# A change to a kernel

A Trainium2 kernel in raw Bass for eight cores. Each change is traced through the code before it is run; then its result is given, and at the end why.

## The inputs

From the reference program:

~~~python
D_MODEL = 1024
BATCH = 8
SEQ = 8192
DEPTH = 1
EPS = 1e-6
D_FF = 2816
A_WIDTH = 1024
A_GROUPS = 8
A_GROUP_DIM = A_WIDTH // A_GROUPS
A_CHUNK = 128
B_HEADS = 4
B_KEY_DIM = D_MODEL // 2
B_VAL_DIM = D_MODEL
B_HEAD_K = B_KEY_DIM // B_HEADS
B_HEAD_V = B_VAL_DIM // B_HEADS
B_GATE_RANK = 16
B_GATE_TAU = 16.0
B_CHUNK = 64
IN_SIZES = (A_WIDTH, A_WIDTH,
            B_KEY_DIM, B_KEY_DIM,
            B_VAL_DIM, B_VAL_DIM,
            B_GATE_RANK,
            2 * D_MODEL)
D_IN = sum(IN_SIZES)
kernel_name = "hybrid_gmlp_gla_macaron_block"
def setup_inputs(seed: int = 0) -> dict:
    key = jax.random.key(seed)
    ks = iter(jax.random.split(key, 32))
    L = DEPTH
    def w(shape, fan_in):
        return jax.random.normal(next(ks), shape, jnp.float32) * fan_in ** -0.5
    def gain(shape):
        return 1.0 + 0.1 * jax.random.normal(next(ks), shape, jnp.float32)
    def small(shape, scale):
        return scale * jax.random.normal(next(ks), shape, jnp.float32)
    return {
        "x": jax.random.normal(next(ks), (BATCH, SEQ, D_MODEL), jnp.float32),
        "ffn1_norm": gain((L, D_MODEL)),
        "ffn1_w_in": w((L, D_MODEL, 2 * D_FF), D_MODEL),
        "ffn1_w_out": w((L, D_FF, D_MODEL), D_FF),
        "mix_norm": gain((L, D_MODEL)),
        "w_in": w((L, D_MODEL, D_IN), D_MODEL),
        "b_gate": small((L, 2 * D_MODEL), 0.1),
        "a_ln_gain": gain((L, A_WIDTH)),
        "a_ln_bias": small((L, A_WIDTH), 0.02),
        "a_w_s": w((L, A_GROUPS, A_CHUNK, A_CHUNK), A_CHUNK),
        "a_b_s": gain((L, A_GROUPS, A_CHUNK)),
        "b_w_alpha": w((L, B_GATE_RANK, B_KEY_DIM), B_GATE_RANK),
        "b_b_alpha": small((L, B_KEY_DIM), 0.5),
        "b_head_norm": gain((L, B_HEADS, B_HEAD_V)),
        "w_proj_a": w((L, A_WIDTH, D_MODEL), A_WIDTH),
        "w_proj_b": w((L, B_VAL_DIM, D_MODEL), B_VAL_DIM),
        "w_o": w((L, D_MODEL, D_MODEL), D_MODEL),
        "ffn2_norm": gain((L, D_MODEL)),
        "ffn2_w_in": w((L, D_MODEL, 2 * D_FF), D_MODEL),
        "ffn2_w_out": w((L, D_FF, D_MODEL), D_FF),
        "final_norm": gain((D_MODEL,)),
    }
~~~

## The kernel

This version passes the check below. Parts that the changes do not touch are left out, as marked.

~~~python
import numpy as np
from contextlib import ExitStack
import concourse.bass as bass
import concourse.mybir as mybir
from concourse.bass_utils import run_bass_kernel_spmd
F32 = mybir.dt.float32
BF16 = mybir.dt.bfloat16
AF = mybir.ActivationFunctionType
ALU = mybir.AluOpType
AX = mybir.AxisListType
D = 1024
DFF = 2816
NF = DFF // 128
T = 512
SEQ = 8192
EPS = 1e-6
QSCALE = 128 ** -0.5
NRING = 4
PAD = 128
C_U, C_VA, C_Q, C_K, C_VB, C_R, C_ALR, C_G = 0, 1024, 2048, 2560, 3072, 4096, 5120, 5136
MW_NAMES = ["k", "q", "vb0", "vb1", "va0", "va1", "r0", "r1", "u0", "u1",
            "g0", "p0", "g1", "p1", "g2", "p2", "g3", "p3", "wo0", "wo1"]
MW = {n: i for i, n in enumerate(MW_NAMES)}
TAB_SET = {"exp": "natural_log_exp_and_others", "silu": "silu_and_others", "gelu": "gelu_and_others"}
SHARED = {
# ... lines 26 to 31 stand in the diff
    "s_decay": ("dec_exp", "dec_ln", "e1", "e2"),
    "s_norm": ("sq0", "ln0", "rstd0", "end_square", "end_ln", "end_rstd"),
    "p_pow": ("rs_mean", "rs_pow", "var_eps", "ln_pow", "ss_pow"),
    "t_first": ("in_a", "in_b", "row_a", "sum0", "ws_sum"),
    "t_decay": ("alr_mm", "dec_mm"),
    "t_end": ("end_mm", "end_sum"),
    "t_attn": ("sc_mm", "kv_mm", "o_mm", "kt_mm", "ogt_mm"),
    "t_gate": ("g_mm", "pa_mm", "pb_mm"),
}
SEMAPHORE = {name: group for group, names in SHARED.items() for name in names}
class Signals:
    def __init__(self, nc, es, known):
        self.nc, self.es, self.known = nc, es, known
        self.sems, self.count, self.found = {}, {}, {}
    def sem(self, name):
        if name not in self.sems:
            self.sems[name] = self.es.enter_context(self.nc.semaphore(name))
            self.count[name] = 0
        return self.sems[name]
    def up(self, name, *key):
        group = SEMAPHORE.get(name, name)
        s = self.sem(group)
        self.count[group] += 1
        self.found[(name,) + key] = (group, self.count[group])
        return s, 1
    def dma(self, name, *key):
        s = self.sem(name)
        self.count[name] += 16
# ... lines 60 to 63 left out
    def at(self, name, *key):
        if self.known is None:
            return self.sem("counting"), 1
        name, value = self.known[(name,) + key]
        return self.sem(name), value
    def put(self, key, what):
        self.found[key] = what
    def get(self, *key):
        return 0 if self.known is None else self.known[key]
def write_program(nc, es, S, n_pass):
# ... lines 74 to 88 left out
    bs_d = dram_in("bs_bc", (128, 1024))
    hg_d = dram_in("hg_bc", (128, 1024))
    wal_d = dram_in("wal4", (128, 512))
    umask_d = dram_in("umask", (128, 128))
    y_d = nc.dram_tensor("y", [n_pass, 4, 128, 2 * T], F32, kind="ExternalOutput").ap()
    w_scr = {k: nc.dram_tensor("s_" + k, [v.shape[0], 128, v.shape[2] + PAD], BF16, kind="Internal").ap()
             for k, v in w_src.items()}
    def sb(name, shape, dt):
        return es.enter_context(nc.sbuf_tensor("sb_" + name, list(shape), dt))
    X = [sb(f"x{i}", (128, 8, T), F32) for i in range(3)]
    H = [sb(f"h{i}", (128, 8, T), BF16) for i in range(2)]
    Bt = sb("Bt", (128, NF, T), BF16)
    uT = sb("uT", (128, 8, T), BF16)
    mt = sb("mt", (128, 8, T), BF16)
    vbm = sb("vbm", (128, 8, 512), BF16)
    ogT = sb("ogT", (128, 4, 8, 128), BF16)
    kptm = sb("kptm", (128, 4, 4, 128), BF16)
    EE = sb("EE", (128, 8192), BF16)
    ring = sb("ring", (128, NRING, 4096), BF16)
    ta = sb("ta", (128, 4, T), F32)
    tq = sb("tq", (128, 2, T), F32)
    acc = sb("acc", (128, T), F32)
    rstd = sb("rstd", (128, T), F32)
    tabA = sb("tabA", (128, 8, 128), F32)
    Tst = sb("Tst", (128, 4, 256), F32)
    hgB = sb("hgB", (128, 1024), F32)
    WsTm = sb("WsTm", (128, 8, 128), BF16)
# ... lines 116 to 121 stand in the diff
    smask = sb("smask", (128, T), BF16)
    cols = sb("cols", (128, 96), F32)
    small = sb("small", (128, 176), F32)
    rq = sb("rq", (128, 80), F32)
    ps = [es.enter_context(nc.psum_tensor(f"ps{b}", [128, 512], F32)) for b in range(8)]
    CN = {"F1": 0, "MX": 8, "F2": 16, "FIN": 24}
    CN_BG, CN_LG, CN_LB, CN_BA = 32, 64, 72, 80
    eps_c = cols[:, 60:61]
    one_c = cols[:, 61:62]
    bgh = small[:, 0:16]
    negh = small[:, 16:32]
    dcol = small[:, 32:48]
    nba = small[:, 48:52]
    def bn6(s):
        return small[:, 56 + 24 * s:68 + 24 * s]
    def mv(s):
        return small[:, 68 + 24 * s:70 + 24 * s]
    def ss(s):
        return small[:, 72 + 24 * s:76 + 24 * s]
    Gf = Bt[:].rearrange("p c n -> p (c n)").bitcast(F32)
    EEf = EE[:].bitcast(F32)
    def Gv(s, half):
        return Gf[:, s * 1024 + half * 512:s * 1024 + half * 512 + 512]
    def G2(s):
        return Gf[:, s * 1024:s * 1024 + 1024]
    def E1(h):
        return EEf[:, 1024 * h:1024 * h + 512]
# ... lines 149 to 162 left out
    def tok(s):
        return slice(s * 128, (s + 1) * 128)
# ... lines 165 to 173 left out
    rs0 = [rstd[:], Tst[:, 0:2, :].rearrange("p h n -> p (h n)"), Tst[:, 2:4, :].rearrange("p h n -> p (h n)")]
# ... lines 175 to 198 left out
    def tensor_program(e):
        held = [None] * 8
        turn = [0]
        def bank(mm, key, freed):
            b = turn[0] % 8
            turn[0] += 1
            if held[b]:
                e.wait_ge(*S.at(*held[b]))
            held[b] = freed
            S.put(("bank", mm) + key, b)
            return b
# ... lines 210 to 219 left out
        def col(i):
            return slice(i * 128, i * 128 + 128)
# ... lines 222 to 242 left out
        def in_unit(blk, j):
            u = ("F1A", "f1i", j)
            W = weights(u) if j > 1 else wview(u, 8, 512)
            if j == 0:
                e.wait_ge(*S.at("raw_h", blk, 7))
            for jj in range(2):
                c = 2 * j + jj
                b = bank("in_a", (blk, c), ("in_scaled", blk, c))
                rows(ps[b][:], W, col(jj), lambda kc: Hx[blk][:, kc, :]).then_inc(*S.up("in_a", blk, c))
                b = bank("in_b", (blk, c), ("in_gated", blk, c))
                rows(ps[b][:], W, col(2 + jj), lambda kc: Hx[blk][:, kc, :]).then_inc(*S.up("in_b", blk, c))
            unit_done(u, "in_b", blk, 2 * j + 1)
        def row_a(m, blk):
            u = ("F1A", "f1o", m)
            W = weights(u)
            b = bank("row_a", (blk, m), ("row_a_out", blk, m))
            for kc in range(NF):
                if m == 0 and kc in (0, 14, 18, 20, 21):
                    e.wait_ge(*S.at("in_gated", blk, {0: 13, 14: 17, 18: 19, 20: 20, 21: 21}[kc]))
                ins = e.matmul(ps[b][:], W[:, kc, :], hid[blk][kc], start=kc == 0, stop=kc == NF - 1)
            ins.then_inc(*S.up("row_a", blk, m))
            unit_done(u, "row_a", blk, m)
        def ws_sums(part):
            for half in range(2):
                if part == 0:
                    wsb.append(bank("ws_sum", (half,), ("tabA",)))
                e.wait_ge(*S.at("ws_part", part))
                ins = e.matmul(ps[wsb[half]][:], ones_b[:], hi_st[:, half * 512:half * 512 + 512],
# ... lines 271 to 287 stand in the diff
            e.wait_ge(*S.at("q_dec", p, 3))
            for h in range(4):
                ins = e.matmul(ps[b][:, col(h)], kp(h)[:, tok(s)], qo(h)[:, tok(s)])
            ins.then_inc(*S.up("sc_mm", p, s))
        def k_transposed(p, s):
            b = bank("kt_mm", (p, s), ("kt", p, s))
            e.wait_ge(*S.at("k_dec", p, 3))
            if p == 0:
                e.wait_ge(*S.at("ident"))
            for h in range(4):
                ins = e.transpose(ps[b][:].bitcast(BF16)[:, 128 * h:128 * h + 128], kp(h)[:, tok(s)], ident[:])
            ins.then_inc(*S.up("kt_mm", p, s))
        def o_transposed(p, s):
            b = bank("ogt_mm", (p, s), ("og_t", p, s))
            e.wait_ge(*S.at("og", p, s, 3))
            for g in range(8):
                ins = e.transpose(ps[b][:].bitcast(BF16)[:, 128 * g:128 * g + 128], og(s % 2)[:, 128 * g:128 * g + 128],
                                  ident[:])
            ins.then_inc(*S.up("ogt_mm", p, s))
        def kv(p, s):
            e.wait_ge(*S.at("kt", p, s))
            for hp in range(2):
                b = bank("kv_mm", (p, s, hp), ("t_new", p, s, 2 * hp + 1))
                e.wait_ge(*S.at("vb", p, s, hp))
                for h in (2 * hp, 2 * hp + 1):
                    o = (h % 2) * 256
                    ins = e.matmul(ps[b][:, o:o + 256], kptm[:, h, s, :], vbm[:, 2 * s + hp, o:o + 256])
                ins.then_inc(*S.up("kv_mm", p, s, hp))
# ... lines 316 to 336 left out
        def mixer(p, hi):
# ... lines 338 to 385 left out
                rows(ps[b][:], W, col(m % 4), lambda kc: H[hi][:, kc, :]).then_inc(*S.up("u_mm", p, m))
                unit_done(u, "u_mm", p, m)
                if m == 1:
                    o_transposed(p, 3)
            for m in range(8):
                j, jj = divmod(m, 2)
                ug, up_ = (p, "mw", MW[f"g{j}"]), (p, "mw", MW[f"p{j}"])
                W = weights(ug)
                for br in range(2):
                    b = bank("g_mm", (p, m, br), ("g_tanh", p, m, br))
                    rows(ps[b][:], W, col(2 * br + jj), lambda kc: H[hi][:, kc, :]).then_inc(*S.up("g_mm", p, m, br))
                unit_done(ug, "g_mm", p, m, 1)
                W = weights(up_)
                b = bank("pa_mm", (p, m), ("pa", p, m))
                for kc in range(8):
                    if m == 0 and kc in (0, 4, 6, 7):
                        e.wait_ge(*S.at("u", p, {0: 3, 4: 5, 6: 6, 7: 7}[kc]))
                    ins = e.matmul(ps[b][:], W[:, kc, col(jj)], uT[:, kc, :], start=kc == 0, stop=kc == 7)
                ins.then_inc(*S.up("pa_mm", p, m))
                b = bank("pb_mm", (p, m), ("pb", p, m))
                if m == 0:
                    for s in range(4):
                        e.wait_ge(*S.at("og_t", p, s))
                rows(ps[b][:], W, col(2 + jj), lambda kc: ogT[:, :, kc, :]).then_inc(*S.up("pb_mm", p, m))
                unit_done(up_, "pb_mm", p, m)
                if p == 0 and 3 <= m:
                    decay(1, 1, m - 3)
# ... lines 413 to 420 stand in the diff
                W = weights(u)
                b = bank("wo_mm", (p, m), ("x_mix", p, m))
                for kc in range(8):
                    if m == 0 and kc in (0, 6, 7) or m == 1 and kc == 0:
                        e.wait_ge(*S.at("merged", p, {0: 5, 6: 6, 7: 7}[kc]))
                    ins = e.matmul(ps[b][:], W[:, kc, col(m % 4)], mt[:, kc, :], start=kc == 0, stop=kc == 7)
                ins.then_inc(*S.up("wo_mm", p, m))
                unit_done(u, "wo_mm", p, m)
        def ffn_in(f, blk, hi, tag, kind, cs):
            for c in cs:
                j, jj = divmod(c, 2)
                u = (tag, kind, j)
                W = weights(u)
                if c == 0:
                    e.wait_ge(*S.at("norm_h", f, blk, 7))
                b = bank("fa_mm", (f, blk, c), ("silu", f, blk, c))
                rows(ps[b][:], W, col(jj), lambda kc: H[hi][:, kc, :]).then_inc(*S.up("fa_mm", f, blk, c))
                b = bank("fb_mm", (f, blk, c), ("gated", f, blk, c))
                rows(ps[b][:], W, col(2 + jj), lambda kc: H[hi][:, kc, :]).then_inc(*S.up("fb_mm", f, blk, c))
                unit_done(u, "fb_mm", f, blk, c)
        def ffn_row(f, blk, tag, kind, m):
            u = (tag, kind, m)
            W = weights(u)
            b = bank("row_mm", (f, blk, m), ("x_ffn", f, blk, m))
            for kc in range(NF):
                if m == 0 and kc in (0, 14, 18, 20, 21):
                    e.wait_ge(*S.at("gated", f, blk, {0: 13, 14: 17, 18: 19, 20: 20, 21: 21}[kc]))
# ... lines 448 to 450 left out
        def ffn_out(f, blk, tag, kind, dec=None):
            for m in range(8):
                ffn_row(f, blk, tag, kind, m)
                if dec and 1 <= m <= 5:
                    decay(dec[0], dec[1], m - 1)
        e.wait_ge(*S.at("zero"))
        zb = bank("zero_mm", (), None)
        for _ in range(8):
            e.matmul(ps[zb][:], ring[:, 3, 0:128], ring[:, 3, 0:512])
        sums = bank("sum0", (), ("rstd0",))
        first_unit(0, 0)
        first_unit(1, 0)
        first_unit(0, 1)
        wsb = []
        for blk, j in [(1, 1), (0, 2), (2, 0), (2, 1), (1, 2), (2, 2)]:
            in_unit(blk, j)
        for j in range(3, 11):
            for blk in range(3):
                in_unit(blk, j)
        for m in range(6):
            for blk in range(3):
                row_a(m, blk)
            if 2 <= m <= 4:
                ws_sums(m - 2)
        row_a(6, 0)
        row_a(7, 0)
        row_a(6, 1)
# ... lines 478 to 488 stand in the diff
            if p == 0:
                mix_out(0)
                hp = 1
            elif p == 1:
                ffn_in("F2", 0, 1 - hp, p, "f2i", range(1))
                mix_out(1)
                ffn_in("F2", 0, 1 - hp, p, "f2i", range(1, NF))
                ffn_out("F2", 0, p, "f2o", (2, hp))
            elif p < LAST:
                ffn_in("F1", p + 1, 1 - hp, p, "f1i", range(1))
                mix_out(p)
                ffn_in("F1", p + 1, 1 - hp, p, "f1i", range(1, NF))
                ffn_out("F1", p + 1, p, "f1o")
                ffn_in("F2", p - 1, hp, p, "f2i", range(NF))
                ffn_out("F2", p - 1, p, "f2o", (p + 1, 1 - hp))
                hp = 1 - hp
            else:
                ffn_in("F2", p - 1, 1 - hp, p, "f2i", range(1))
                mix_out(p)
                ffn_in("F2", p - 1, 1 - hp, p, "f2i", range(1, NF))
                ffn_out("F2", p - 1, p, "f2o")
                ffn_in("F2", p, hp, "END", "f2i", range(NF))
                for m in range(4):
                    ffn_row("F2", p, "END", "f2o", m)
                for half in range(2):
                    tk = slice(half * 256, half * 256 + 256)
                    for m in range(4, 8):
# ... lines 516 to 518 left out
                        rows(ps[b][:, 0:256], W, slice(0, 128), lambda kc: Bt[:, kc, tk], NF).then_inc(
# ... lines 520 to 522 left out
                    e.matmul(ps[b][:, 0:256], ones_b[:], tq[:, half, :].bitcast(BF16)[:, 0:256]).then_inc(
                        *S.up("end_sum", half))
    def scalar_program(e):
# ... lines 526 to 541 left out
        def square(kind, blk, c, ready):
# ... lines 543 to 552 left out
            e.activation(out=tq[:, c % 2, :], in_=x[:, c, :], func=AF.Square).then_inc(
                *S.up("square", kind, blk, c))
        def silu_a(blk, c):
            tables("silu")
            i = S.get("tp", blk, c)
            e.wait_ge(*S.at("in_scaled", blk, c))
            e.activation(out=ta[:, i, :], in_=ta[:, i, :], func=AF.Silu).then_inc(*S.up("in_silu", blk, c))
        def decay_head(blk, h):
            t = temp("dec", (blk, h), ("scan", blk, h))
            tables("exp")
            e.wait_ge(*S.at("dec_mm", blk, h))
            e.activation(out=t, in_=ps[S.get("bank", "dec_mm", blk, h)][:], func=AF.Exp, scale=-1.0,
                         bias=nba[:, h:h + 1]).then_inc(*S.up("dec_exp", blk, h))
            e.wait_ge(*S.at("dec_exp", blk, h))
            e.activation(out=t, in_=t, func=AF.Ln, bias=one_c).then_inc(*S.up("dec_ln", blk, h))
        def decay_exp(blk, h):
            tables("exp")
            e.wait_ge(*S.at("scan", blk, h))
            e.activation(out=E1(h), in_=E2(h), func=AF.Exp, scale=-1.0 / 16.0).then_inc(*S.up("e1", blk, h))
            e.wait_ge(*S.at("e1", blk, h))
            e.activation(out=E2(h), in_=E2(h), func=AF.Exp, scale=1.0 / 16.0).then_inc(*S.up("e2", blk, h))
        def vb(p, s, half):
            e.wait_ge(*S.at("vb_mm", p, s, half))
            e.copy(out=vbm[:, 2 * s + half, :], in_=ps[S.get("bank", "vb_mm", p, s, half)][:]).then_inc(
                *S.up("vb", p, s, half))
        def k_copy(p, s):
            e.wait_ge(*S.at("kt_mm", p, s))
            e.copy(out=kptm[:, :, s, :], in_=ps[S.get("bank", "kt_mm", p, s)][:].bitcast(BF16)[:, 0:512].rearrange(
                "p (h n) -> p h n", h=4)).then_inc(*S.up("kt", p, s))
        def o_copy(p, s):
            e.wait_ge(*S.at("ogt_mm", p, s))
            e.copy(out=ogT[:, s, :, :], in_=ps[S.get("bank", "ogt_mm", p, s)][:].bitcast(BF16).rearrange(
                "p (g n) -> p g n", g=8)).then_inc(*S.up("og_t", p, s))
        def state(p, s):
            for h in range(4):
                e.wait_ge(*S.at("t_new", p, s, h))
                e.activation(out=Sbf(s + 1)[:, 256 * h:256 * h + 256], in_=Tst[:, h, :], func=AF.Copy,
                             scale=dcol[:, 4 * h + s:4 * h + s + 1]).then_inc(*S.up("sbf", p, s + 1, h))
        def va(p, s, half):
            tables("gelu")
            e.wait_ge(*S.at("va_mm", p, s, half))
            e.activation(out=Gv(s, half), in_=ps[S.get("bank", "va_mm", p, s, half)][:], func=AF.Gelu).then_inc(
                *S.up("va", p, s, half))
        def o_squares(p, s):
            for hp in range(2):
                e.wait_ge(*S.at("o_mm", p, s, hp))
                for h in (2 * hp, 2 * hp + 1):
                    t = temp("o_sq", (p, s, h), ("o_sq", p, s, h))
                    e.activation(out=t[:, 0:256], in_=ps[S.get("bank", "o_mm", p, s, hp)][:, (h % 2) * 256:(h % 2) * 256 + 256],
                                 func=AF.Square, accum_out=ss(s)[:, h:h + 1]).then_inc(*S.up("o_sq", p, s, h))
        def r_tanh(p, s, half):
# ... lines 604 to 606 left out
            e.activation(out=t, in_=ps[S.get("bank", "r_mm", p, s, half)][:], func=AF.Tanh, scale=0.5).then_inc(
                *S.up("r_tanh", p, s, half))
        def u_gelu(p, m):
# ... lines 610 to 612 left out
            e.activation(out=t, in_=ps[S.get("bank", "u_mm", p, m)][:], func=AF.Gelu).then_inc(*S.up("u_gelu", p, m))
        def g_tanh(p, m, br):
# ... lines 615 to 617 left out
            e.activation(out=t, in_=ps[S.get("bank", "g_mm", p, m, br)][:], func=AF.Tanh,
                         bias=bgh[:, 8 * br + m:8 * br + m + 1], scale=0.5).then_inc(*S.up("g_tanh", p, m, br))
        def silu(f, blk, c):
# ... lines 621 to 623 left out
            e.activation(out=t, in_=ps[S.get("bank", "fa_mm", f, blk, c)][:], func=AF.Silu).then_inc(
                *S.up("silu", f, blk, c))
        def norm_squares(kind, blk):
            for c in range(8):
                if kind == "F1":
                    ready = (f"x{buf(blk)}{c // 2}", blk)
                elif kind == "MX":
                    ready = ("row_a_out", blk, c) if blk < 3 else ("x_ffn", "F1", blk, c)
                elif kind == "F2":
# ... lines 633 to 645 left out
        e.activation(out=rstd[:], in_=ps[S.get("bank", "sum0")][:], func=AF.Ln, bias=eps_c, scale=1.0 / D).then_inc(
# ... lines 647 to 663 left out
        for blk, j in [(1, 1), (0, 2), (2, 0), (2, 1), (1, 2), (2, 2)] + \
# ... lines 665 to 670 left out
        for h in range(4):
            decay_head(0, h)
            decay_exp(0, h)
        for p in range(n_pass):
# ... lines 675 to 680 left out
            else:
                e.wait_ge(*S.at("t_zero"))
            e.wait_ge(*S.at("q_dec", p, 0))
            e.copy(out=Sbf(0), in_=Tst[:].rearrange("p h n -> p (h n)")).then_inc(*S.up("sbf", p, 0, 3))
# ... lines 685 to 688 left out
            vb(p, 1, 0)
            vb(p, 1, 1)
            k_copy(p, 2)
            k_copy(p, 3)
            state(p, 0)
            vb(p, 2, 0)
            vb(p, 2, 1)
            state(p, 1)
            vb(p, 3, 0)
            vb(p, 3, 1)
            state(p, 2)
            for s in range(4):
                va(p, s, 0)
                va(p, s, 1)
            for s in range(4):
                o_squares(p, s)
                r_tanh(p, s, 0)
                r_tanh(p, s, 1)
                if s > 0:
                    o_copy(p, s - 1)
            if p >= 2:
                fill = norm_squares("F1", p + 1) if not last else norm_squares("F2", p - 1)
            for m in range(8):
                u_gelu(p, m)
                if m == 1:
                    o_copy(p, 3)
                next(fill, None)
            for m in range(8):
                g_tanh(p, m, 0)
                g_tanh(p, m, 1)
                if p == 0 and m >= 5:
                    decay_head(1, m - 5)
                    decay_exp(1, m - 5)
            if p == 0:
                decay_head(1, 3)
                decay_exp(1, 3)
                continue
            if p == 1:
                silu("F2", 0, 0)
                for c in range(1, NF):
                    silu("F2", 0, c)
                    if c == 1:
                        fill = norm_squares("MX", 2)
                    next(fill, None)
                    next(fill, None)
                nxt = 2
            elif not last:
                fill = norm_squares("F2", p - 1)
                for c in range(NF):
                    silu("F1", p + 1, c)
                    if c > 0:
                        next(fill, None)
                        next(fill, None)
                for _ in norm_squares("MX", p + 1):
                    pass
                for c in range(NF):
                    silu("F2", p - 1, c)
                nxt = p + 1
            else:
                fill = norm_squares("F2", p)
                silu("F2", p - 1, 0)
                for c in range(1, NF):
                    silu("F2", p - 1, c)
                    next(fill, None)
                    next(fill, None)
                for _ in norm_squares("FIN", p - 1):
# ... lines 755 to 760 left out
            for h in range(4):
                decay_head(nxt, h)
                decay_exp(nxt, h)
# ... lines 764 to 769 left out
        for half in range(2):
            tk = slice(half * 256, half * 256 + 256)
# ... lines 772 to 777 left out
            e.activation(out=rstd[:, tk], in_=ps[S.get("bank", "end_sum", half)][:, 0:256], func=AF.Ln, bias=eps_c,
# ... lines 779 to 781 left out
    def vector_program(e):
# ... lines 783 to 791 left out
        def sq_add(kind, blk, c):
# ... lines 793 to 795 left out
            e.tensor_tensor(out=acc[:], in0=acc[:], in1=tq[:, c % 2, :], op=ALU.add).then_inc(
                *S.up("sq_add", kind, blk, c))
        def sums_to_pool(kind, blk, t):
# ... lines 799 to 804 left out
            e.tensor_reduce(out=R[:, 0:16], in_=t.rearrange("p (t n) -> p t n", t=16), axis=AX.X,
                            op=ALU.add).then_inc(*S.up("rs_part", n))
# ... lines 807 to 811 left out
            e.tensor_reduce(out=rq[0:32, 64:80], in_=R[0:32, :].rearrange("p (q t) -> p t q", q=4), axis=AX.X,
                            op=ALU.add).then_inc(*S.up("rs_sum", kind, blk))
# ... lines 814 to 821 left out
        def norm(kind, blk, hi=None):
# ... lines 823 to 840 left out
            e.wait_ge(*S.at(*arrived))
            e.tensor_scalar(out=Hx[blk][:, c, :], in0=X[blk][:, c, :], scalar1=cols[:, c:c + 1], scalar2=None,
                            op0=ALU.mult).then_inc(*S.up("raw_h", blk, c))
        def cast_piece(j, c):
            e.wait_ge(*S.at(f"wf{c}", j))
            e.tensor_copy(out=ring[:, j, 512 * c:512 * c + 512], in_=EEf[:, 512 * c:512 * c + 512]).then_inc(
                *S.up("w_cast", j, c))
        def in_scale(blk, c):
            i = tp[0] % 4
            tp[0] += 1
            S.put(("tp", blk, c), i)
            e.wait_ge(*S.at("in_a", blk, c))
            e.tensor_tensor(out=ta[:, i, :], in0=ps[S.get("bank", "in_a", blk, c)][:], in1=rs0[blk],
                            op=ALU.mult).then_inc(*S.up("in_scaled", blk, c))
        def in_gate(blk, c):
            e.wait_ge(*S.at("in_silu", blk, c))
            e.wait_ge(*S.at("in_b", blk, c))
            e.tensor_tensor(out=hid[blk][c], in0=ps[S.get("bank", "in_b", blk, c)][:],
                            in1=ta[:, S.get("tp", blk, c), :], op=ALU.mult).then_inc(*S.up("in_gated", blk, c))
        def row_a(m, blk):
            i = tp[0] % 4
            tp[0] += 1
            e.wait_ge(*S.at("row_a", blk, m))
            e.tensor_tensor(out=ta[:, i, :], in0=ps[S.get("bank", "row_a", blk, m)][:], in1=rs0[blk],
                            op=ALU.mult).then_inc(*S.up("row_a_scaled", blk, m))
            e.wait_ge(*S.at("row_a_scaled", blk, m))
            e.scalar_tensor_tensor(out=X[blk][:, m, :], in0=ta[:, i, :], scalar=0.5, in1=X[blk][:, m, :],
# ... lines 868 to 874 stand in the diff
                                 op0=ALU.mult, op1=ALU.add).then_inc(*S.up("scan", blk, h))
        def chunk_decay(blk, h):
            e.wait_ge(*S.at("e1", blk, h))
            e.tensor_copy(out=dcol[:, 4 * h:4 * h + 4],
                          in_=E1(h).rearrange("p (s n) -> p s n", s=4)[:, :, 127]).then_inc(*S.up("dcol", blk, h))
        def x_row(done, mm, mmkey, dst):
            e.wait_ge(*S.at(mm, *mmkey))
            e.scalar_tensor_tensor(out=dst, in0=ps[S.get("bank", mm, *mmkey)][:], scalar=0.5, in1=dst,
                                   op0=ALU.mult, op1=ALU.add).then_inc(*S.up(*done))
        def gated(f, blk, c):
            e.wait_ge(*S.at("silu", f, blk, c))
            e.wait_ge(*S.at("fb_mm", f, blk, c))
            e.tensor_tensor(out=Bt[:, c, :], in0=ps[S.get("bank", "fb_mm", f, blk, c)][:],
                            in1=ta[:, S.get("ta", "f", f, blk, c), :], op=ALU.mult).then_inc(
                                *S.up("gated", f, blk, c))
        def score_mask(p, s):
            e.wait_ge(*S.at("sc_mm", p, s))
            e.tensor_tensor(out=scm(s).rearrange("p (h n) -> p h n", h=4),
                            in0=ps[S.get("bank", "sc_mm", p, s)][:].rearrange("p (h n) -> p h n", h=4),
                            in1=mask1[:].unsqueeze(1).to_broadcast([128, 4, 128]), op=ALU.mult).then_inc(
                                *S.up("scm", p, s))
        def state(p, s):
            for h in range(4):
                if h % 2 == 0:
                    e.wait_ge(*S.at("kv_mm", p, s, h // 2))
                e.wait_ge(*S.at("sbf", p, s, h if s else 3))
                sc = 1.0 if s == 0 else dcol[:, 4 * h + s - 1:4 * h + s]
                o = (h % 2) * 256
                e.scalar_tensor_tensor(out=Tst[:, h, :], in0=Tst[:, h, :], scalar=sc,
                                       in1=ps[S.get("bank", "kv_mm", p, s, h // 2)][:, o:o + 256],
                                       op0=ALU.mult, op1=ALU.add).then_inc(*S.up("t_new", p, s, h))
# ... lines 906 to 917 left out
        def r_gated(p, s, half):
# ... lines 919 to 921 left out
            e.scalar_tensor_tensor(out=Gv(s, half), in0=ta[:, S.get("ta", "r", p, s, half), :], scalar=1.0,
                                   in1=ps[S.get("bank", "r_mm", p, s, half)][:], op0=ALU.add,
                                   op1=ALU.mult).then_inc(*S.up("r_gated", p, s, half))
        def o_gated(p, s):
# ... lines 926 to 928 left out
            for h in range(4):
# ... lines 930 to 932 left out
                e.scalar_tensor_tensor(out=og(s % 2)[:, h * 256:h * 256 + 256],
                                       in0=ps[S.get("bank", "o_mm", p, s, h // 2)][:, o:o + 256],
                                       scalar=ss(s)[:, h:h + 1], in1=G2(s)[:, h * 256:h * 256 + 256],
                                       op0=ALU.mult, op1=ALU.mult).then_inc(*S.up("og", p, s, h))
        def spatial(p, m):
            e.wait_ge(*S.at("sp_mm", p, m))
            e.scalar_tensor_tensor(out=sp_t(m).rearrange("p (s n) -> p s n", s=4),
                                   in0=ps[S.get("bank", "sp_mm", p, m)][:].rearrange("p (s n) -> p s n", s=4),
                                   scalar=cols[:, CN_LG + m:CN_LG + m + 1],
                                   in1=tabA[:, m, :].unsqueeze(1).to_broadcast([128, 4, 128]),
                                   op0=ALU.mult, op1=ALU.add).then_inc(*S.up("sp", p, m))
        def u_gated(p, m):
            e.wait_ge(*S.at("u_gelu", p, m))
            e.wait_ge(*S.at("sp", p, m))
            e.tensor_tensor(out=uT[:, m, :], in0=ta[:, S.get("ta", "u", p, m), :], in1=sp_t(m),
                            op=ALU.mult).then_inc(*S.up("u", p, m))
        def branch(p, m, br):
            name, mm = ("pa", "pa_mm") if br == 0 else ("pb", "pb_mm")
            t = ta[:, S.get("ta", "g", p, m, br), :]
            e.wait_ge(*S.at("g_tanh", p, m, br))
            e.wait_ge(*S.at(mm, p, m))
            e.scalar_tensor_tensor(out=t, in0=t, scalar=1.0, in1=ps[S.get("bank", mm, p, m)][:], op0=ALU.add,
                                   op1=ALU.mult).then_inc(*S.up(name, p, m))
        def merge(p, m):
            e.wait_ge(*S.at("pa", p, m))
            e.wait_ge(*S.at("pb", p, m))
            e.tensor_tensor(out=mt[:, m, :], in0=ta[:, S.get("ta", "g", p, m, 0), :],
                            in1=ta[:, S.get("ta", "g", p, m, 1), :], op=ALU.add).then_inc(*S.up("merged", p, m))
# ... lines 961 to 1003 left out
        for blk, j in [(0, 2), (2, 0), (2, 1), (1, 2), (2, 2)] + [(blk, j) for j in range(3, 11) for blk in range(3)]:
# ... lines 1005 to 1007 left out
        def constants():
# ... lines 1009 to 1014 left out
            e.tensor_copy(out=wal4[:], in_=wal_st)
# ... lines 1016 to 1042 left out
            for g in range(8):
                ins = e.scalar_tensor_tensor(
                    out=tabA[:, g, :], in0=ps[S.get("bank", "ws_sum", g // 4)][:, (g % 4) * 128:(g % 4) * 128 + 128],
                    scalar=cols[:, CN_LB + g:CN_LB + g + 1], in1=tabA[:, g, :], op0=ALU.mult, op1=ALU.add)
# ... lines 1047 to 1049 left out
        for m in range(6):
            for blk in range(3):
                row_a(m, blk)
            next(made, None)
            if m > 0:
                sq_add("MX", 0, m)
        row_a(6, 0)
        sq_add("MX", 0, 6)
        row_a(7, 0)
        sq_add("MX", 0, 7)
        def rest(kind, blk, hi):
            x = X[buf(blk)]
            sums_to_pool(kind, blk, rstd[:])
            yield
            scale_from_pool(kind, blk, rstd[:])
            e.wait_ge(*S.at("rstd", kind, blk))
            yield
            for c in range(8):
                e.scalar_tensor_tensor(out=H[hi][:, c, :], in0=x[:, c, :],
                                       scalar=cols[:, CN[kind] + c:CN[kind] + c + 1], in1=rstd[:], op0=ALU.mult,
                                       op1=ALU.mult).then_inc(*S.up("norm_h", kind, blk, c))
            yield
        fill[0] = rest("MX", 0, 0)
        step()
        row_a(6, 1)
        step()
        step()
        row_a(6, 2)
        row_a(7, 1)
        for _ in made:
            pass
        alr_copy(0)
        scan(0, 0)
        chunk_decay(0, 0)
        scan(0, 1)
        chunk_decay(0, 1)
        row_a(7, 2)
        e.memset(Tst[:].rearrange("p h n -> p (h n)"), 0.0).then_inc(*S.up("t_zero"))
        scan(0, 2)
        chunk_decay(0, 2)
        scan(0, 3)
        chunk_decay(0, 3)
        hp = 0
        for p in range(n_pass):
            early, last = p < 2, p == LAST
            if p == 0:
                fill[0] = norm("MX", 1, 1)
            elif p == 1:
                fill[0] = norm("F2", 0, 1 - hp)
            for h in range(4):
                e.wait_ge(*S.at("k_mm", p, h))
                e.wait_ge(*S.at("e2", p, h))
                e.tensor_tensor(out=kp(h), in0=ps[S.get("bank", "k_mm", p, h)][:], in1=E2(h), op=ALU.mult).then_inc(
                    *S.up("k_dec", p, h))
                step()
            for h in range(4):
                e.wait_ge(*S.at("q_mm", p, h))
                e.scalar_tensor_tensor(out=qo(h), in0=ps[S.get("bank", "q_mm", p, h)][:], scalar=QSCALE, in1=E1(h),
                                       op0=ALU.mult, op1=ALU.mult).then_inc(*S.up("q_dec", p, h))
                step()
            step(2)
            score_mask(p, 0)
            score_mask(p, 1)
            step(2)
            state(p, 0)
            score_mask(p, 2)
            step(2)
            state(p, 1)
            score_mask(p, 3)
            step(2)
            state(p, 2)
            step()
            ln_stats(p, 0)
            state(p, 3)
            ln_apply(p, 0)
            for s in range(1, 4):
                step(2)
                ln_stats(p, s)
                ln_apply(p, s)
            flush()
            for s in range(4):
                r_gated(p, s, 0)
                r_gated(p, s, 1)
                o_gated(p, s)
            if p >= 2:
                fill[0] = norm("F1", p + 1, 1 - hp) if not last else norm("F2", p - 1, 1 - hp)
            for m in range(8):
                spatial(p, m)
                u_gated(p, m)
                step()
            for m in range(8):
                branch(p, m, 0)
                step(2)
                branch(p, m, 1)
                merge(p, m)
                step(2)
                if p == 0 and m == 3:
                    alr_copy(1)
                if p == 0 and m >= 5:
                    scan(1, m - 5)
                    chunk_decay(1, m - 5)
            flush()
            if p == 0:
                scan(1, 3)
                chunk_decay(1, 3)
                mix_rows(0)
                hp = 1
                continue
            if p == 1:
                gated("F2", 0, 0)
                mix_rows(1)
                fill[0] = norm("MX", 2, hp)
                for c in range(1, NF):
                    gated("F2", 0, c)
                    step(2)
                flush()
                prev, nxt, hn = 0, 2, hp
            elif not last:
                gated("F1", p + 1, 0)
                mix_rows(p)
                fill[0] = norm("F2", p - 1, hp)
                for c in range(1, NF):
                    gated("F1", p + 1, c)
                    step(2)
                flush()
                fill[0] = norm("MX", p + 1, 1 - hp)
                for m in range(8):
                    x_row(("x_ffn", "F1", p + 1, m), "row_mm", ("F1", p + 1, m), X[buf(p + 1)][:, m, :])
                    if m > 0:
                        step()
                for c in range(NF):
                    gated("F2", p - 1, c)
                    step(2)
                flush()
                prev, nxt = p - 1, p + 1
# ... lines 1185 to 1204 left out
            for m in range(8):
# ... lines 1206 to 1208 left out
                if 2 <= m <= 5:
                    scan(nxt, m - 2)
                    chunk_decay(nxt, m - 2)
# ... lines 1212 to 1217 left out
        for half in range(2):
            tk = slice(half * 256, half * 256 + 256)
            for m in range(4, 8):
                e.wait_ge(*S.at("end_mm", half, m))
                e.scalar_tensor_tensor(out=x[:, m, tk], in0=ps[S.get("bank", "end_mm", half, m)][:, 0:256], scalar=0.5,
                                       in1=x[:, m, tk], op0=ALU.mult, op1=ALU.add).then_inc(*S.up("x_end", half, m))
# ... lines 1224 to 1226 left out
        for half in range(2):
            tk = slice(half * 256, half * 256 + 256)
# ... lines 1229 to 1232 left out
    def end_add(e, half, m):
        tk = slice(half * 256, half * 256 + 256)
        t = ta[:, S.get("ta", "end", half, m), 0:256]
# ... lines 1236 to 1240 left out
        if m < 7:
            e.tensor_tensor(out=acc[:, tk], in0=acc[:, tk], in1=t, op=ALU.add).then_inc(*S.up("end_add", half, m))
        else:
            ins = e.tensor_tensor(out=tq[:, half, :].bitcast(BF16)[:, 0:256], in0=acc[:, tk], in1=t, op=ALU.add)
            ins.then_inc(*S.up("end_add", half, 7))
            S.same(("end_sq", half), ("end_add", half, 7))
    def gpsimd_program(e):
# ... lines 1248 to 1272 left out
        def row_scale(kind, blk):
            r = rq[0:32, 64:80]
            e.wait_ge(*S.at("rs_sum", kind, blk))
            e.tensor_scalar(out=r, in0=r, scalar1=1.0 / D, scalar2=EPS, op0=ALU.mult, op1=ALU.add).then_inc(
# ... lines 1277 to 1279 left out
        def inv_sqrt(ap, add, n, ready, done):
            e.wait_ge(*S.at(*ready))
            e.tensor_scalar(out=ap, in0=ap, scalar1=add, scalar2=None, op0=ALU.add).then_inc(*S.up("var_eps", *done))
# ... lines 1283 to 1293 left out
        for m in range(6):
            if 15 + m < 19:
                e.wait_ge(*S.at("row_a", 2, m))
                cast_load(15 + m)
            convert(1, "row_a", 2, m)
        row_scale("MX", 0)
        convert(1, "row_a", 2, 6)
        convert(1, "dec_mm", 0, 3)
        for p in range(n_pass):
# ... lines 1303 to 1305 left out
            elif p == 1:
# ... lines 1307 to 1312 left out
            for h in range(4):
                e.wait_ge(*S.at("t_new", p, 3, h))
                e.tensor_scalar(out=Tst[:, h, :], in0=Tst[:, h, :], scalar1=dcol[:, 4 * h + 3:4 * h + 4], scalar2=1.0,
# ... lines 1316 to 1331 left out
            elif p > 1 and not last:
# ... lines 1333 to 1335 left out
            elif last:
# ... lines 1337 to 1339 left out
    def sync_program(e):
# ... lines 1341 to 1352 left out
        def load_to(*upto):
            while at_[0] <= place[upto]:
# ... lines 1355 to 1362 left out
                if u[1:] not in seen:
                    seen.add(u[1:])
# ... lines 1365 to 1424 left out
        for half in range(2):
            tk = slice(half * 256, half * 256 + 256)
# ... lines 1427 to 1430 left out
        for blk in range(LAST - 3, LAST):
# ... lines 1432 to 1459 left out
def make_in_maps(inputs, n_tok=SEQ, n_cores=8):
# ... lines 1461 to 1475 left out
    bs = np.ascontiguousarray(np.broadcast_to(f("a_b_s")[0].reshape(1, 1024), (128, 1024)))
# ... lines 1477 to 1489 left out
    for name in MW_NAMES:
        if name in starts:
            mix.append(_tiles(win, starts[name] + ar(512)))
        elif name[0] == "g":
# ... lines 1494 to 1496 left out
        elif name[0] == "p":
# ... lines 1498 to 1504 left out
    shared = {
# ... lines 1506 to 1512 left out
        "cols": cols, "wst": wst, "bs_bc": bs, "hg_bc": hg, "wal4": wal.reshape(128, 512),
# ... lines 1514 to 1536 left out
~~~

## The check

Each version is built for the chip and then run in the instruction-level simulator with its race detector on. The run must end, and the outputs must be finite and agree with the reference within bounds. A version can fail by a data race, a semaphore race, a deadlock, NaN or inf, wrong values, a read of memory that it has not written, or a refusal by the build. The simulator fills memory that was never written with NaN and refuses most reads of bytes that still belong to an earlier tile. The race detector takes semaphore waits and drains, with what follows from them, as order. Queue order serves between TensorE's matmuls and transposes, except in the row-tile case below; on another engine it does not order a compute instruction's write after an earlier compute instruction's read, whatever the distance. It also counts as data races, when nothing orders them, two engines on one PSUM bank and 32-partition quadrant, reads included; two matmuls from different row tiles of one tiling mode into one bank and quadrant; and two Pool instructions in which different Q7 cores both read or both write the same 16 partitions, the cores being counted from each operand's start partition. A wait on an engine's compute instruction covers its earlier compute instructions. Most reads of SBUF or PSUM bytes last written under another tensor's name are refused, padding included.

## Change 1, to the kernel above

~~~diff
--- before.py
+++ after.py
@@ -26,6 +26,7 @@
     "v_setup": ("zero", "negh", "smask_1", "wm", "ws_part", "hgB", "nba", "tabA", "t_zero", "ident"),
     "v_norm": ("sums_read", "rs_part", "rs_moved", "rs_sum", "rs_spread", "rstd"),
     "v_first": ("in_scaled", "in_gated", "row_a_scaled", "row_a_out"),
+    "v_alr": ("alr4", "alr2", "alr1", "alr"),
     "v_ln": ("bn", "mv", "ln"),
     "v_merge": ("pa", "pb", "merged"),
     "v_end": ("x_end", "end_add", "end_h"),
@@ -116,6 +117,7 @@
     wal4 = sb("wal4", (128, 512), BF16)
     walr = sb("walr", (128, 8, 32), BF16)
     alr = sb("alr", (128, T), BF16)
+    alr4 = tq[:, 0, :]
     mask1 = sb("mask1", (128, 128), BF16)
     ones_b = sb("ones_b", (128, 128), BF16)
     ident = sb("ident", (128, 128), BF16)
@@ -271,17 +273,20 @@
                                start=part == 0, stop=part == 2)
             ins.then_inc(*S.up("ws_sum", part))
         def decay_alr(blk, hi):
-            b = bank("alr_mm", (blk,), ("alr", blk))
+            b = bank("alr_mm", (blk,), ("alr4", blk))
             e.wait_ge(*S.at("norm_h", "MX", blk, 7))
             for kc in range(8):
                 j = kc % 4
                 ins = e.matmul(ps[b][32 * j:32 * j + 32, :], walr[:, kc, :], H[hi][:, kc, :],
                                start=kc < 4, stop=kc >= 4, tile_position=(0, 32 * j))
             ins.then_inc(*S.up("alr_mm", blk))
-        def decay_head(blk, h):
-            b = bank("dec_mm", (blk, h), ("dec_exp", blk, h))
+        def decay_heads(blk):
+            bs = [bank("dec_mm", (blk, h), ("dec_exp", blk, h)) for h in range(4)]
             e.wait_ge(*S.at("alr", blk))
-            e.matmul(ps[b][:], wal4[:, h * 128:h * 128 + 128], alr[:]).then_inc(*S.up("dec_mm", blk, h))
+            for h in range(4):
+                rw = slice(32 * h, 32 * h + 32)
+                ins = e.matmul(ps[bs[h]][:], wal4[rw, h * 128:h * 128 + 128], alr[rw, :], tile_position=(32 * h, 0))
+                ins.then_inc(*S.up("dec_mm", blk, h))
         def scores(p, s):
             b = bank("sc_mm", (p, s), ("scm", p, s))
             e.wait_ge(*S.at("k_dec", p, 3))
@@ -413,8 +418,8 @@
         def decay(blk, hi, i):
             if i == 0:
                 decay_alr(blk, hi)
-            else:
-                decay_head(blk, i - 1)
+            elif i == 1:
+                decay_heads(blk)
         def mix_out(p):
             for m in range(8):
                 u = (p, "mw", MW[f"wo{m // 4}"])
@@ -478,11 +483,8 @@
         row_a(6, 2)
         row_a(7, 1)
         decay(0, 0, 0)
+        row_a(7, 2)
         decay(0, 0, 1)
-        decay(0, 0, 2)
-        row_a(7, 2)
-        decay(0, 0, 3)
-        decay(0, 0, 4)
         hp = 0
         for p in range(n_pass):
             mixer(p, hp)
@@ -868,7 +870,18 @@
                                    op0=ALU.mult, op1=ALU.add).then_inc(*S.up("row_a_out", blk, m))
         def alr_copy(blk):
             e.wait_ge(*S.at("alr_mm", blk))
-            e.tensor_copy(out=alr[:], in_=ps[S.get("bank", "alr_mm", blk)][:]).then_inc(*S.up("alr", blk))
+            e.tensor_copy(out=alr4, in_=ps[S.get("bank", "alr_mm", blk)][:]).then_inc(*S.up("alr4", blk))
+            e.wait_ge(*S.at("alr4", blk))
+            e.tensor_tensor(out=alr4[0:32, :], in0=alr4[0:32, :], in1=alr4[32:64, :], op=ALU.add)
+            e.tensor_tensor(out=alr4[64:96, :], in0=alr4[64:96, :], in1=alr4[96:128, :], op=ALU.add).then_inc(
+                *S.up("alr2", blk))
+            e.wait_ge(*S.at("alr2", blk))
+            e.tensor_tensor(out=alr[0:32, :], in0=alr4[0:32, :], in1=alr4[64:96, :], op=ALU.add).then_inc(
+                *S.up("alr1", blk))
+            e.wait_ge(*S.at("alr1", blk))
+            for h in range(1, 4):
+                ins = e.tensor_copy(out=alr[32 * h:32 * h + 32, :], in_=alr[0:32, :])
+            ins.then_inc(*S.up("alr", blk))
         def scan(blk, h):
             e.wait_ge(*S.at("dec_ln", blk, h))
             e.tensor_tensor_scan(out=E2(h), data0=smask[:], data1=ta[:, S.get("ta", "dec", blk, h), :], initial=0.0,
~~~

### Trace

1. Hunks in the diff's order.
- (a) `SHARED` gains a Vector group `v_alr` with `alr4, alr2, alr1, alr`.
- (b) `alr4 = tq[:, 0, :]` is a new fp32 view, 128 by 512, over the first square buffer. It takes no space.
- (c) `decay_alr` now has its bank freed by `alr4`.
- (d) `decay_head` becomes `decay_heads`: four banks taken at once, one wait on `alr`, four 32-row matmuls at `tile_position=(32 * h, 0)`.
- (e) `decay` issues all heads at `i == 1` and nothing for `i` of 2 to 4.
- (f) The start-up order becomes `decay(0,0,0)`, `row_a(7, 2)`, `decay(0,0,1)`.
- (g) `alr_copy` becomes a PSUM copy, three adds across partition blocks and three copies.

2. (a) Semaphore values. Vector alone increments the group, in the order `alr4`, `alr2`, `alr1`, `alr`, so block 0 gives 1, 2, 3, 4 and block 1 gives 5 to 8. The old `alr` used a semaphore of its own, and `at` looks values up through `found`, so the new numbers are followed. The first add carries no increment. The second add's increment covers it, since a wait on an engine's compute instruction covers its earlier compute instructions. The three final copies share the increment on the last in the same way.

3. (b) Is `tq` slot 0 free when `alr4` is written?
- `alr_copy` waits for `alr_mm`, and `decay_alr` first waits for `S.at("norm_h", "MX", blk, 7)`. That Vector instruction comes after the block's `sq_add` reads, so the write-after-read on Vector is ordered by a wait and not by the queue.
- A later square on ScalarE that stands after `decay_head(blk, ...)` in program order follows `dec_mm`, which follows `alr`, which follows the last read of `alr4`.
- For block 1 the next printed squares are in `p == 1`, after `decay_head(1, 3)`. For later blocks, `norm_squares("F1", p + 1)` also stands after the decays.
- Lines 665 to 670 and 675 to 680 are left out, so the place of the `MX` 1 squares is not seen. No fault is shown.

4. (c) The bank of `alr_mm` is read only by the new PSUM copy, whose completion is `alr4`. The adds work in SBUF. Freeing on `alr4` is therefore late enough.

5. (d) Operands of the head matmuls. `wal4[rw, h*128:...]` has K = 32 and M = 128, `alr[rw, :]` has K = 32 and N = 512, and the row tile is 32h, which matches the start partition as the Trainium skill's tensor engine page demands. Each output is 512 fp32, one bank. Four successive `bank` calls give four different banks, so no two row tiles share one. Values require `wal4` to repeat its block in each 32 rows. The old sum over four partial blocks needs that too, although the host lines that build it are left out.

6. (d) The four increments go to `t_decay` from different row tiles. Could the wait for head 0 be met by head 1's increment? The tensor engine page states that matmuls complete in program order, concurrent row tiles included. The check withholds queue order only from different row tiles of one tiling mode in one bank and quadrant, and these four have a bank each, so no fault is seen.

7. (d, e) Bank rotation for block 1 in `mixer(0)`. After m = 3, `decay(1, 1, 0)` takes one bank. At m = 4, `g_mm`, `g_mm`, `pa_mm` and `pb_mm` take four, then `decay(1, 1, 1)` takes four. Call these B, B+1, B+2, B+3, freed by `dec_exp(1, 0..3)`. At m = 5 the gate takes B+4 to B+7. At m = 6, `g_mm(0, 6, 0)` needs B and waits for `dec_exp(1, 0)`, and `g_mm(0, 6, 1)` needs B+1 and waits for `dec_exp(1, 1)`.

8. Does ScalarE reach `dec_exp(1, 1)`? Its loop runs `g_tanh(p, m, 0)`, `g_tanh(p, m, 1)`, and then at `m >= 5` `decay_head(1, m - 5)`. Head 0 is done after m = 5. Head 1 stands after `g_tanh(0, 6, 1)`, which reads the bank of `g_mm(0, 6, 1)`. TensorE holds that matmul until `dec_exp(1, 1)`. Each waits for the other for ever. The old code took one head per m (head 0 at m = 4, head 1 at m = 5), so it never held a head's bank across the gate that precedes its reader. This is a certain deadlock if the program is run.

9. (f) Start-up. `row_a(7, 2)` moves before the heads. Vector runs `alr_copy(0)` and two scans before its own `row_a(7, 2)`. Those scans wait for ScalarE heads 0 and 1, hence for `dec_mm`. TensorE issues `row_a(7, 2)` without needing Vector's row 7 of block 2, then takes four banks with older owners. No printed wait there closes a cycle: eight bank turns back from the heads lie earlier rows, which Vector handles before `alr_copy(0)`.

10. (g) Legality of the adds.
- `e.tensor_tensor(out=alr4[0:32, :], in0=alr4[0:32, :], in1=alr4[32:64, :], op=ALU.add)` has two SBUF tensor inputs, starting at partitions 0 and 32.
- The second add has 64 and 96. The third has 0 and 64.
- The Trainium skill's vector engine page says that the compiler back end compares the start partitions of the SBUF inputs of `tensor_tensor` and refuses the instruction with NCC_IBIR297 when they differ. It also lists such pairs as able to hang the chip together with a later Vector instruction.
- Neither input is in PSUM, because the copy has just moved the data to SBUF, so the rule applies to all three adds.
- The final `tensor_copy` instructions from `alr[0:32]` to other blocks have a single input and are not touched by that rule.

11. Weighing. Two faults are certain on every schedule. The mismatched input partitions in `alr_copy` are met when the kernel is built for the chip. The bank cycle between `g_mm(0, 6, 1)` and `dec_exp(1, 1)` is met only when the program runs, or when a build looks for cycles. The build refusal comes first by the stated rule. Were the back end's comparison not applied in this build, the deadlock would follow. The forecast is a refused build, with a deadlock as the runner-up.

Verdict before the run: the build refuses it (chance of passing: 3 in 100).

### Result

The version deadlocked.

~~~text
DeadlockException: Deadlock detected!
simulate(): machine quiescent with 5 timeline(s) still parked — deadlock:
  Core 0: PE waits for ACT, ACT waits for PE.
  Core 0: PE is stuck at I-2831 (EventSemaphore, just before kernel.py:220): s_decay (Sem116) is 20 and must be >= 21. ACT I-37047 (Activation, kernel.py:566) would add 1, but comes 5 instructions after I-37042, where ACT is stuck; 235 more instructions would add to it.
  Core 0: ACT is stuck at I-37042 (EventSemaphore, just before kernel.py:620): t_gate (Sem140) is 25 and must be >= 26. PE I-2839 (Matmult, kernel.py:220) would add 1, but comes 8 instructions after I-2831, where PE is stuck; 486 more instructions would add to it.
  Core 0: DVE is stuck at I-45031 (EventSemaphore, just before kernel.py:967): t_gate (Sem140) is 25 and must be >= 27. PE I-2839 (Matmult, kernel.py:220) would add 1, but comes 8 instructions after I-2831, where PE is stuck; 486 more instructions would add to it.
  Core 0: SP is stuck at I-56133 (EventSemaphore, just before kernel.py:1382): t_gate (Sem140) is 25 and must be >= 30. PE I-2839 (Matmult, kernel.py:220) would add 1, but comes 8 instructions after I-2831, where PE is stuck; 486 more instructions would add to it.
  Core 0: PL is stuck at I-54872 (EventSemaphore, just before kernel.py:1274): t_gate (Sem140) is 25 and must be >= 28. PE I-2839 (Matmult, kernel.py:220) would add 1, but comes 8 instructions after I-2831, where PE is stuck; 486 more instructions would add to it.
~~~

## Trying a fix

Step 8 found it: PE's `s_decay` 21 is `dec_exp(1, 1)`, ACT's `t_gate` 26 is `g_mm(0, 6, 1)`. The repair keeps the grouped heads but puts them behind the last gate matmuls, and their ScalarE and Vector readers behind both gate loops, never earlier than before.

~~~diff
--- before.py
+++ after.py
@@ -414,6 +414,6 @@
                 rows(ps[b][:], W, col(2 + jj), lambda kc: ogT[:, :, kc, :]).then_inc(*S.up("pb_mm", p, m))
                 unit_done(up_, "pb_mm", p, m)
-                if p == 0 and 3 <= m:
-                    decay(1, 1, m - 3)
+                if p == 0 and m in (3, 7):
+                    decay(1, 1, m // 7)
         def decay(blk, hi, i):
             if i == 0:
@@ -719,10 +719,8 @@
                 g_tanh(p, m, 0)
                 g_tanh(p, m, 1)
-                if p == 0 and m >= 5:
-                    decay_head(1, m - 5)
-                    decay_exp(1, m - 5)
             if p == 0:
-                decay_head(1, 3)
-                decay_exp(1, 3)
+                for h in range(4):
+                    decay_head(1, h)
+                    decay_exp(1, h)
                 continue
             if p == 1:
@@ -1159,11 +1157,9 @@
                 if p == 0 and m == 3:
                     alr_copy(1)
-                if p == 0 and m >= 5:
-                    scan(1, m - 5)
-                    chunk_decay(1, m - 5)
             flush()
             if p == 0:
-                scan(1, 3)
-                chunk_decay(1, 3)
+                for h in range(4):
+                    scan(1, h)
+                    chunk_decay(1, h)
                 mix_rows(0)
                 hp = 1
~~~

The four heads now reuse the banks of m = 6, whose readers precede the heads on both engines; `wo_mm` 4 to 7 reuse the heads' banks after ScalarE can free them. In `ffn_out` the head readers have no such cycle. Start-up already ran the mixed-partition adds. What remains is a left-out user of `tq` slot 0 or a race across row tiles that the deadlock hid; both look unlikely. Chance of passing: 80 in 100.

The patched version passed the check.

The run confirms that the cycle is gone and that no race or wrong value was behind it; the patched version was not run on a chip. The patch cures the fault and keeps the four heads grouped on their row tiles. It gives up the placing of block 1's heads, exponentials and scans among the gate's steps: they now stand behind the last gate step, the scans before `mix_rows(0)`. No hunk was tested alone, and no other printed place needs mending to pass this check.

## Why change 1 failed

The rule comes from the code: `bank` waits on `held[b]`, the last reader of the bank taken eight turns earlier, and each engine's queue is in order. Before the change the next users of the banks of heads 0 and 1 were `pa_mm(0, 6)` and `pa_mm(0, 7)`, and ScalarE reached each head without needing those matmuls or later ones. The waits are ordinary semaphore waits, so a chip would hang too if its back end let the program through (inferred, not run).

The trace in hindsight. Steps 7 and 8 found the exact cycle. Step 11 went wrong by ranking step 10's `in0=alr4[0:32, :], in1=alr4[32:64, :]` above it. The skill page does say that the compiler back end refuses such a `tensor_tensor` with NCC_IBIR297. The trace assumed that this check's build applies that comparison, which nothing printed stated, while the deadlock followed from the printed waits of `bank` and the printed order of the queues. Only the wait of `g_tanh` for `g_mm` stands in left-out lines; its read of that bank requires it, and the message shows it. The message shows the program running, so the build in this check did not refuse the adds, and step 11's "Two faults are certain on every schedule" holds here for the deadlock only.

The patched version still has all three adds, which by the page the back end refuses; this check's build did not refuse them. Step 10 also left the page's hang clause unworked: the second inputs start in quadrants 1, 3 and 2, and waits stand after the second and third adds, so that clause is not met among the three.

Step 8's account of the old code is false: head 0's bank was held across the m = 5 gate, which precedes its reader.

To carry over. When a change alters the turns in which rotating PSUM banks are taken, write out the next user of each bank. Then check, over every engine's queue, that the reader freeing the bank can be reached without that user or anything behind it on TensorE. Rank a cycle that the printed code closes above a build refusal whose application by this check is not shown.
